# A change to a kernel

A Trainium2 kernel in Tile. Each change is traced through the code before it is run; then its result is given, and at the end why.

## The inputs

From the reference program:

~~~python
D_MODEL = 2048
BATCH = 1
SEQ = 256
DEPTH = 1
DEC_BATCH = 1
DEC_SEQ = 64
PAST_LEN = 512
CHUNK = 64
ATTN_WIDTH = 1024
SGU_WIDTH = 1024
HEAD_DIM = 64
N_HEADS = ATTN_WIDTH // HEAD_DIM
N_KV_HEADS = 2
GQA_GROUP = N_HEADS // N_KV_HEADS
WINDOW = 128
N_BAND = WINDOW // CHUNK
N_BUCKETS = 32
MAX_DISTANCE = 128
SGU_CHUNK = 128
SGU_GROUPS = 8
SGU_GROUP_CH = SGU_WIDTH // SGU_GROUPS
D_FF = 4 * D_MODEL
KV_WIDTH = N_KV_HEADS * HEAD_DIM
IN_WIDTH = ATTN_WIDTH + 2 * KV_WIDTH + 2 * SGU_WIDTH
EPS = 1e-6
NEG_INF = -1e30
kernel_name = 'hymba_swa_sink_gmlp_stream_step'
_drawn_inputs = setup_inputs
def setup_inputs(seed: int = 0) -> dict:
    key = jax.random.key(seed)
    ks = jax.random.split(key, 20)
    f32 = jnp.float32
    cache_len = min(WINDOW, PAST_LEN)
    def nrm(k, shape, scale):
        return jax.random.normal(k, shape, f32) * scale
    def gain(k, shape):
        return 1.0 + 0.05 * jax.random.normal(k, shape, f32)
    return {
        'x_prompt': nrm(ks[0], (BATCH, SEQ, D_MODEL), 1.0),
        'x_sample': nrm(ks[1], (DEC_BATCH, DEC_SEQ, D_MODEL), 1.0),
        'cache_attn_k': nrm(ks[2], (DEPTH, DEC_BATCH, cache_len, N_KV_HEADS, HEAD_DIM), 1.0),
        'cache_attn_v': nrm(ks[3], (DEPTH, DEC_BATCH, cache_len, N_KV_HEADS, HEAD_DIM), 1.0),
        'rel_bias_table': nrm(ks[4], (N_BUCKETS, N_HEADS), 0.5),
        'ln_mix_g': gain(ks[5], (DEPTH, D_MODEL)),
        'w_in': nrm(ks[6], (DEPTH, D_MODEL, IN_WIDTH), D_MODEL ** -0.5),
        'q_norm_g': gain(ks[7], (DEPTH, HEAD_DIM)),
        'k_norm_g': gain(ks[8], (DEPTH, HEAD_DIM)),
        'attn_sinks': nrm(ks[9], (DEPTH, N_KV_HEADS, GQA_GROUP), 0.5),
        'sgu_norm_g': gain(ks[10], (DEPTH, SGU_WIDTH)),
        'sgu_w': nrm(ks[11], (DEPTH, SGU_GROUPS, SGU_CHUNK, SGU_CHUNK), SGU_CHUNK ** -0.5),
        'sgu_b': 1.0 + 0.1 * jax.random.normal(ks[12], (DEPTH, SGU_GROUPS, SGU_CHUNK), f32),
        'out_norm_attn_g': gain(ks[13], (DEPTH, ATTN_WIDTH)),
        'out_norm_sgu_g': gain(ks[14], (DEPTH, SGU_WIDTH)),
        'w_out': nrm(ks[15], (DEPTH, ATTN_WIDTH + SGU_WIDTH, D_MODEL), (ATTN_WIDTH + SGU_WIDTH) ** -0.5),
        'ln_ffn_g': gain(ks[16], (DEPTH, D_MODEL)),
        'w_ffn_up': nrm(ks[17], (DEPTH, D_MODEL, D_FF), D_MODEL ** -0.5),
        'w_ffn_down': nrm(ks[18], (DEPTH, D_FF, D_MODEL), D_FF ** -0.5),
    }
def setup_inputs(seed=0):
    import zlib
    import numpy as np
    out = dict(_drawn_inputs(seed))
    spreads = {}
    factors = {'attn_sinks': 8.0}
    for name, (base, spread) in spreads.items():
        noise = np.random.default_rng([zlib.crc32(name.encode()), seed]).standard_normal(out[name].shape)
        drawn = base * np.exp(spread * noise) if base else spread * noise
        out[name] = __import__('jax').numpy.asarray(drawn.astype(out[name].dtype))
    for name, factor in factors.items():
        out[name] = (out[name] * factor).astype(out[name].dtype)
    return out
~~~

## The kernel

This version passes the check below.

~~~python
from contextlib import ExitStack, nullcontext
import concourse.bass as bass
import concourse.tile as tile
from concourse import mybir
from concourse._compat import with_exitstack
from concourse.masks import make_identity
F32 = mybir.dt.float32
F32R = mybir.dt.float32r
I32 = mybir.dt.int32
AF = mybir.ActivationFunctionType
ALU = mybir.AluOpType
AX = mybir.AxisListType
P = 128
T = 320
TP = 384
TT = [(0, 128), (128, 128), (256, 64)]
DM = 2048
KT = DM // P
DFF = 8192
FB = 16
EPS = 1e-6
GELU_A = 0.044715
GELU_S = 0.7978845608028654
HD = 64
@with_exitstack
def hymba_step_kernel(ctx: ExitStack, tc: tile.TileContext, i, o):
    nc = tc.nc
    const = ctx.enter_context(tc.tile_pool(name="const", bufs=1))
    actp = ctx.enter_context(tc.tile_pool(name="actp", bufs=2))
    wp = ctx.enter_context(tc.tile_pool(name="wp", bufs=3))
    sm = ctx.enter_context(tc.tile_pool(name="sm", bufs=2))
    phase1 = ExitStack()
    at = phase1.enter_context(tc.tile_pool(name="at", bufs=2))
    dram = ctx.enter_context(tc.tile_pool(name="dram", bufs=1, space=bass.MemoryType.DRAM))
    ps_acc = ctx.enter_context(tc.tile_pool(name="ps_acc", bufs=2, space=bass.MemoryType.PSUM))
    ps_sc = ctx.enter_context(tc.tile_pool(name="ps_sc", bufs=1, space=bass.MemoryType.PSUM))
    ps_m = ctx.enter_context(tc.tile_pool(name="ps_m", bufs=2, space=bass.MemoryType.PSUM))
    def misc():
        return ps_m.tile([P, 512], F32, name="misc", tag="misc")
    def score_bank(p, name="s_ps"):
        return ps_sc.tile([P, 512], F32, name=f"{name}{p}", tag=f"s{p}")
    def big(name):
        return actp.tile([P, KT, T], F32R, name=name, tag="A", bufs=2)
    def blk(name, shape, dt=F32):
        return actp.tile(shape, dt, name=name, tag="B", bufs=6)
    xv = i["xT"].rearrange("(kt p) t -> p kt t", p=P)
    xT = const.tile([P, KT, T], F32, name="xT")
    cols = const.tile([P, 58], F32, name="cols")
    g_mix, g_ffn = cols[:, 0:16], cols[:, 16:32]
    g_oa, g_os = cols[:, 32:40], cols[:, 40:48]
    g_q, g_k = cols[:, 48:49], cols[:, 49:50]
    g_sv = cols[:, 50:58]
    tab = const.tile([32, 16], F32, name="tab")
    oneh = sm.tile([32, 255], F32, name="oneh", tag="w1", bufs=3)
    nc.scalar.dma_start(out=cols, in_=i["cols"])
    idle = sm.tile([P, 256], F32, name="idle", tag="w1", bufs=3)
    nc.vector.memset(idle, 0.0)
    ident = const.tile([P, P], F32, name="ident")
    make_identity(nc, ident)
    nhalf = const.tile([P, 16], F32, name="nhalf")
    nc.vector.memset(nhalf, -0.5)
    warm = const.tile([P, 1], F32, name="warm")
    nc.scalar.activation(out=warm, in_=nhalf[:, 0:1], func=AF.Exp)
    warm_ps = misc()
    for _ in range(3):
        nc.tensor.matmul(out=warm_ps[:, 0:256], lhsT=idle[:, 0:128], rhs=idle[:, 0:256], start=True, stop=True)
    inv_1k = const.tile([P, 1], F32, name="inv_1k")
    nc.vector.memset(inv_1k, 1.0 / 1024)
    mean_dm = const.tile([P, P], F32R, name="mean_dm")
    nc.gpsimd.memset(mean_dm.bitcast(F32), 1.0 / DM)
    mean_1k = const.tile([P, P], F32R, name="mean_1k")
    nc.gpsimd.memset(mean_1k.bitcast(F32), 1.0 / 1024)
    mean_hd = const.tile([P, P], F32R, name="mean_hd")
    nc.gpsimd.memset(mean_hd.bitcast(F32), 0.0)
    for h in range(2):
        nc.gpsimd.memset(mean_hd[h * HD:(h + 1) * HD, h * HD:(h + 1) * HD].bitcast(F32), 1.0 / HD)
    hone = const.tile([P, 2], F32, name="hone")
    nc.vector.memset(hone, 0.0)
    nc.vector.memset(hone[0:HD, 0:1], 1.0)
    nc.vector.memset(hone[HD:P, 1:2], 1.0)
    loads, between, rests, steps, narrow, carry = [], [], [], [], [], []
    def load(out, in_):
        for o_, i_ in [(out, in_)] + [between.pop(0) for _ in range(min(4, len(between)))]:
            with tc.issue_after(loads[-1].ins) if loads else nullcontext():
                loads.append(nc.sync.dma_start(out=o_, in_=i_))
    def halves(raw, hi, lo, pinned=False):
        pin = tc.keep_in_program_order if pinned else lambda ins: ins
        return (pin(nc.scalar.activation(out=hi, in_=raw, func=AF.Copy)).ins,
                pin(nc.vector.tensor_tensor(out=lo, in0=raw, in1=hi.bitcast(F32), op=ALU.subtract)).ins)
    def w_tiles():
        return (wp.tile([P, 4, 256], F32R, name="w_hi", tag="w_hi", bufs=3),
                wp.tile([P, 4, 256], F32R, name="w_lo", tag="w_lo", bufs=3))
    def products(w, k0, nk, c0, ps, rh, rl, deep=None, between_pieces={}, halves_behind={}):
        wv = w.rearrange("(kt p) n -> p kt n", p=P)
        behind = carry.pop() if carry else None
        steps.clear()
        for a in range(0, nk, 4):
            raw = (deep or wp).tile([P, 4, 256], F32, name="w_raw", tag="w_raw")
            hi, lo = w_tiles()
            load(raw, wv[:, k0 + a:k0 + a + 4, c0:c0 + 256])
            with tc.issue_after(halves_behind[a // 4]()) if a // 4 in halves_behind else nullcontext():
                high, low = halves(raw, hi, lo)
            tail = isinstance(ps, list) and a + 4 == nk
            for k, g in [(k, g) for g in range(2) for k in range(4)] if tail else [(k, g) for k in range(4) for g in range(2)]:
                kk = a + k
                for x, (w_, r_) in enumerate(((hi, rh), (hi, rl), (lo, rh))):
                    out = ps[g][:, 0:T] if isinstance(ps, list) else ps[:, g, 0:T]
                    with tc.issue_after(behind) if behind else nullcontext():
                        mm = nc.tensor.matmul(out=out, lhsT=w_[:, k, g * P:(g + 1) * P], rhs=r_(kk),
                                              start=(kk == 0 and x == 0), stop=(kk == nk - 1 and x == 2))
            steps.append((high, low, mm.ins))
            if a // 4 in between_pieces:
                with tc.issue_after(mm.ins):
                    between_pieces[a // 4]()
                    behind = narrow[-1]
                if a + 4 == nk:
                    carry.append(behind)
    def sums(name):
        return sm.tile([P, T], F32, name=name, tag="ssq", bufs=2)
    def acc_tile():
        return ps_acc.tile([P, 2, 512], F32, name="acc", tag="acc")
    def product(w, k0, nk, c0, rh, rl, deep=None, apart=False, **kw):
        ps = [misc(), misc()] if apart else acc_tile()
        products(w, k0, nk, c0, ps, rh, rl, deep=deep, **kw)
        return ps
    def rstd_rows(sq, weight, eps):
        st = misc()
        for t in range(3):
            mm = nc.tensor.matmul(out=st[:, t:t + 1], lhsT=sq[:, t * P:(t + 1) * P], rhs=weight, start=True, stop=True)
        narrow.append(mm.ins)
        r = sm.tile([P, 3], F32, name="r_rows", tag="r_rows")
        nc.vector.tensor_scalar(out=r, in0=st[:, 0:3], scalar1=eps, scalar2=None, op0=ALU.add)
        rs = sm.tile([P, 3], F32, name="rs_rows", tag="rs_rows")
        nc.gpsimd.tensor_tensor(out=rs, in0=r, in1=nhalf[:, 0:3], op=ALU.pow)
        return rs
    def rstd(acc, mean, eps, out):
        hl = sm.tile([P, 2, T], F32R, name="n_hl", tag="w2", bufs=4)
        hi, lo = hl[:, 0], hl[:, 1]
        nc.scalar.activation(out=hi, in_=acc, func=AF.Copy)
        rests.append(nc.vector.tensor_tensor(out=lo, in0=acc, in1=hi.bitcast(F32), op=ALU.subtract).ins)
        ps = misc()
        nc.tensor.matmul(out=ps[:, 0:T], lhsT=mean, rhs=hi, start=True, stop=False)
        narrow.append(nc.tensor.matmul(out=ps[:, 0:T], lhsT=mean, rhs=lo, start=False, stop=True).ins)
        xt = sm.tile([P, 2, T], F32, name="n_xt", tag="w2", bufs=4)
        x, t = xt[:, 0], xt[:, 1]
        nc.vector.tensor_scalar(out=x, in0=ps[:, 0:T], scalar1=eps, scalar2=3e38, op0=ALU.add, op1=ALU.min)
        nc.vector.tensor_scalar(out=out.bitcast(I32), in0=x.bitcast(I32), scalar1=-0.5, scalar2=float(0x5F3759DF),
                                op0=ALU.mult, op1=ALU.add)
        for _ in range(3):
            nc.vector.tensor_tensor(out=t, in0=out, in1=out, op=ALU.mult)
            nc.vector.scalar_tensor_tensor(out=t, in0=t, scalar=-0.5, in1=x, op0=ALU.mult, op1=ALU.mult)
            nc.vector.scalar_tensor_tensor(out=out, in0=t, scalar=1.5, in1=out, op0=ALU.add, op1=ALU.mult)
        return out
    def spread(rs, out):
        bc = misc()
        for t, (t0, n) in enumerate(TT):
            mm = nc.tensor.matmul(out=bc[:, t0:t0 + n], lhsT=rs[:, t:t + 1].to_broadcast([P, P]),
                                  rhs=ident[:, 0:n], start=True, stop=True)
        narrow.append(mm.ins)
        nc.vector.tensor_copy(out=out, in_=bc[:, 0:T])
        return out
    def rstd_b(name):
        return sm.tile([P, T], F32, name=name, tag="rstd_b", bufs=2)
    def split(src, g, hi, lo, pinned=False):
        pin = tc.keep_in_program_order if pinned else lambda ins: ins
        pin(nc.scalar.activation(out=hi, in_=src, func=AF.Copy, scale=g))
        pin(nc.vector.scalar_tensor_tensor(out=lo, in0=src, scalar=g, in1=hi.bitcast(F32), op0=ALU.mult,
                                           op1=ALU.subtract))
    XH, XL = big("XH"), big("XL")
    xh, xl = (lambda k: XH[:, k]), (lambda k: XL[:, k])
    w_in = i["w_in"]
    qT = blk("qT", [P, 5, 8, 64])
    ao = blk("ao", [P, 8, T])
    kv_ps = acc_tile()
    q0_ps = [score_bank(g, "q0_ps") for g in range(2)]
    wv = w_in.rearrange("(kt p) n -> p kt n", p=P)
    for a, n in [(a, 1) for a in range(8)] + [(a, 2) for a in range(8, KT, 2)]:
        if a % 4 == 0:
            ahead = blk("w_first", [P, 2, 4, 256])
        raw = ahead[:, :, a % 4:a % 4 + n]
        load(xT[:, a:a + n], xv[:, a:a + n])
        for k in range(n if a else 0):
            load(raw[:, :, k], wv[:, a + k, 0:2048].rearrange("p (j c) -> p j c", j=2)[:, :, 0:256])
        for k in range(a, a + n):
            split(xT[:, k], g_mix[:, k:k + 1], XH[:, k], XL[:, k], pinned=True)
        hi, lo = [t.rearrange("p (j k) c -> p j k c", j=2)[:, :, 0:n] for t in w_tiles()]
        if a:
            high, low = halves(raw, hi, lo, pinned=True)
        else:
            for j in range(2):
                load(raw[:, j, 0], wv[:, 0, j * 1024:j * 1024 + 256])
                high, low = halves(raw[:, j, 0], hi[:, j, 0], lo[:, j, 0], pinned=True)
        for x, (w_, r_) in enumerate(((hi, xh), (hi, xl), (lo, xh))):
            for j, k, g in [(j, k, g) for j in range(2) for k in range(n) for g in range(2)]:
                ps = q0_ps[g] if j == 0 else kv_ps[:, g]
                mm = nc.tensor.matmul(out=ps[:, 0:T], lhsT=w_[:, j, k, g * P:(g + 1) * P], rhs=r_(a + k),
                                      start=(a + k == 0 and x == 0), stop=(a + k == KT - 1 and x == 2))
        steps.append((high, low, mm.ins))
        if a == 2:
            between.extend(((oneh, i["onehot"]), (tab, i["table"])))
        if a == 5:
            b_ps = misc()
            with tc.issue_after(mm.ins):
                nc.tensor.matmul(out=b_ps[0:16, 0:255], lhsT=tab, rhs=oneh, start=True, stop=True)
        if a == 7:
            b_row = sm.tile([16, 255], F32, name="b_row", tag="w1", bufs=3)
            with tc.issue_after(low):
                nc.vector.tensor_copy(out=b_row, in_=b_ps[0:16, 0:255])
            b_dram = dram.tile([16, 15, 255], F32, name="b_dram")
            nc.gpsimd.dma_start(out=b_dram, in_=b_row[:, None, :].to_broadcast([16, 15, 255]))
    kvx = blk("kvx", [P, 768])
    kn = kvx[:, 0:448]
    vT = kvx[:, 448:768]
    nc.sync.dma_start(out=kn[:, 256:384], in_=i["ckT"])
    kzv = blk("kzv", [P, 2176])
    kz = kzv[:, 0:896].rearrange("p (h k) -> p h k", h=2)
    vz = kzv[:, 896:1664].rearrange("p (x h d) -> p x h d", x=6, h=2)
    cv = i["cv"].rearrange("k (h d) -> k h d", h=2)
    vC = vz[:, 5]
    between.append((vC[0:96], cv[0:96]))
    sinks = at.tile([P, 8], F32, name="sinks", bufs=1)
    nc.sync.dma_start(out=sinks, in_=i["sinks"])
    sgb = at.tile([P, 8, P], F32, name="sgb", bufs=1)
    wsT = at.tile([P, 8, P], F32, name="wsT", bufs=1)
    bias = at.tile([P, 2, 4, 192], F32, name="bias", bufs=1)
    HS = 15 * 255
    for hh in range(2):
        for p in range(2):
            for j in range(4):
                src = bass.AP(tensor=b_dram.tensor, offset=b_dram.offset + (4 * j + 2 * hh + p) * HS + 63,
                              ap=[[247, 8], [254, 8], [1, 192]])
                between.append((bias[hh * HD:(hh + 1) * HD, p, j], src))
    between.append((sgb.rearrange("p g i -> p (g i)"), i["sgu_b"].to_broadcast([P, 1024])))
    between.append((wsT, i["sgu_wT"]))
    ssq2 = sm.tile([P, 2, T], F32, name="ssq2", tag="w2", bufs=4)
    for k in range(0, KT, 2):
        sq = sm.tile([P, 2, T], F32, name="sq2", tag="w2", bufs=4) if k else ssq2
        with tc.issue_after(steps[min(8 + k // 2, 11)][0]):
            nc.scalar.activation(out=sq, in_=xT[:, k:k + 2], func=AF.Square)
        if k:
            nc.vector.tensor_tensor(out=ssq2, in0=ssq2, in1=sq, op=ALU.add)
    ssq = sums("ssq")
    nc.vector.tensor_tensor(out=ssq, in0=ssq2[:, 0], in1=ssq2[:, 1], op=ALU.add)
    kv = sm.tile([P, 2, T], F32, name="kv", tag="w2", bufs=4)
    with tc.issue_after(steps[-1][0]):
        nc.scalar.activation(out=kv, in_=kv_ps[:, :, 0:T], func=AF.Copy)
    rk, rx = rstd_b("rk"), rstd_b("rx")
    rq = at.tile([P, 4, 10], F32, name="rq", bufs=1)
    def evict_q(g, q_ps):
        qg = qT[:, :, 2 * g:2 * g + 2]
        rx_b = rx.rearrange("p (b t) -> p b t", b=5)
        if g == 0:
            for a in range(2):
                nc.vector.tensor_tensor(out=qg[:, :, a], in0=q_ps[a][:, 0:T].rearrange("p (b t) -> p b t", b=5),
                                        in1=rx_b, op=ALU.mult)
        else:
            nc.vector.tensor_tensor(out=qg.rearrange("p b a t -> p a b t"),
                                    in0=q_ps[:, :, 0:T].rearrange("p a (b t) -> p a b t", b=5),
                                    in1=rx_b[:, None].to_broadcast([P, 2, 5, 64]), op=ALU.mult)
        sq = sm.tile([P, 5, 2, 64], F32, name="qsq", tag="w2", bufs=4)
        nc.scalar.activation(out=sq, in_=qg, func=AF.Square)
        return sq
    def norm_q(g, sq):
        st = misc()
        for b in range(5):
            mm = nc.tensor.matmul(out=st[:, 2 * b:2 * b + 2], lhsT=sq[:, b].rearrange("p a t -> p (a t)"), rhs=hone,
                                  start=True, stop=True)
        narrow.append(mm.ins)
        r = at.tile([P, 10], F32, name="r_q", tag="r_q")
        nc.vector.tensor_scalar(out=r, in0=st[:, 0:10], scalar1=HD * EPS, scalar2=None, op0=ALU.add)
        nc.gpsimd.tensor_tensor(out=rq[:, g], in0=r, in1=nhalf[:, 0:10], op=ALU.pow)
    vn = {t0: vz[:, x] for x, t0 in enumerate((0, 96, 64, 160, 224))}
    def values(*xs):
        for x in xs:
            t0, n = ((0, 128), (96, 96), (64, 96), (160, 96), (224, 96))[x]
            vps = misc()
            narrow.append(nc.tensor.transpose(out=vps[0:n, 0:P], in_=vT[:, t0:t0 + n], identity=ident).ins)
            nc.vector.tensor_copy(out=vn[t0][0:n], in_=vps[0:n, 0:P].rearrange("k (h d) -> k h d", h=2))
    q1_ps = product(w_in, 0, KT, 256, xh, xl, between_pieces={0: lambda: rstd(ssq, mean_dm, EPS, rx)},
                    halves_behind={2: lambda: rests[-1]})
    zk = kv[:, 0]
    nc.vector.tensor_tensor(out=zk, in0=zk, in1=rx, op=ALU.mult)
    nc.vector.tensor_tensor(out=vT, in0=kv[:, 1], in1=rx, op=ALU.mult)
    ksq = sums("ksq")
    nc.scalar.activation(out=ksq, in_=zk, func=AF.Square)
    q0_sq = evict_q(0, q0_ps)
    q1_sq = []
    def first_norms():
        rstd(ksq, mean_hd, EPS, rk)
        norm_q(0, q0_sq)
        q1_sq.append(evict_q(1, q1_ps))
    def keys():
        for dst, c in ((kn[:, 0:256], slice(0, 256)), (kn[:, 384:448], slice(256, 320))):
            nc.vector.scalar_tensor_tensor(out=dst, in0=zk[:, c], scalar=g_k, in1=rk[:, c], op0=ALU.mult, op1=ALU.mult)
        for h in range(2):
            hs = slice(h * HD, (h + 1) * HD)
            nc.vector.tensor_scalar(out=kz[hs, h], in0=kn[hs], scalar1=g_q[hs], scalar2=None, op0=ALU.mult)
        nc.gpsimd.dma_start(out=kz[HD:P, 0], in_=kz[0:HD, 0])
        nc.gpsimd.dma_start(out=kz[0:HD, 1], in_=kz[HD:P, 1])
        nc.gpsimd.dma_start(out=o["kpT"], in_=kn[:, 128:256])
        nc.gpsimd.dma_start(out=o["ksT"], in_=kn[:, 384:448])
        nc.gpsimd.dma_start(out=o["vpT"], in_=vT[:, 128:256])
        nc.gpsimd.dma_start(out=o["vsT"], in_=vT[:, 256:320])
        values(0, 1)
    q2_ps = product(w_in, 0, KT, 512, xh, xl,
                    between_pieces={0: first_norms, 1: lambda: norm_q(1, q1_sq[0]), 2: keys,
                                    3: lambda: values(2, 3)})
    q2_sq = evict_q(2, q2_ps)
    blocks = [
        (0, 0, 64, 128, [(vn[0], 128)]),
        (64, 0, 128, 64, [(vn[0], 128)]),
        (128, 0, 192, 0, [(vn[0], 96), (vn[96], 96)]),
        (192, 64, 192, 0, [(vn[64], 96), (vn[160], 96)]),
        (256, 256, 192, 0, [(vC, 96), (vn[224], 96)]),
    ]
    sinks_pj = sinks.rearrange("x (p j) -> x p j", p=2)
    units = [(b, kv) for kv in range(2) for b in range(5)]
    probs, turned = {}, {}
    room = blk("vnat", [P, 2560])
    vnat = room[:, 0:2048].rearrange("p (t c) -> p t c", t=2)
    pts = [kzv[:, 1664:2176], room[:, 2048:2560]]
    def scores(u):
        blk_, kv = units[u]
        q0, k0, nk, b0, parts = blocks[blk_]
        js = slice(2 * kv, 2 * kv + 2)
        s_ps = [score_bank(p) for p in range(2)]
        for j in range(2):
            a = 2 * (2 * kv + j)
            for p in range(2):
                hs = slice(p * HD, (p + 1) * HD)
                mm = nc.tensor.matmul(out=s_ps[p][:, j * nk:(j + 1) * nk],
                                      lhsT=qT[hs, blk_, a:a + 2].rearrange("p a t -> p (a t)"),
                                      rhs=kz[hs, kv, k0:k0 + nk], start=True, stop=True)
        narrow.append(mm.ins)
        s = at.tile([P, 2, 2, 192], F32, name="s", tag="s", bufs=3)
        if nk < P:
            nc.gpsimd.memset(s[:, :, :, nk:P], 0.0)
        for p in range(2):
            for j in range(2):
                c = 2 * blk_ + p
                nc.vector.scalar_tensor_tensor(out=s[:, p, j, 0:nk], in0=s_ps[p][:, j * nk:(j + 1) * nk],
                                               scalar=rq[:, 2 * kv + j, c:c + 1],
                                               in1=bias[:, p, 2 * kv + j, b0:b0 + nk], op0=ALU.mult, op1=ALU.add)
        m = at.tile([P, 2, 2], F32, name="m", tag="m")
        nc.vector.tensor_reduce(out=m, in_=s[:, :, :, 0:nk], axis=AX.X, op=ALU.max)
        sk = sinks_pj[:, :, js]
        nc.vector.tensor_tensor(out=m, in0=m, in1=sk, op=ALU.max)
        nm = at.tile([P, 2, 2], F32, name="nm", tag="nm")
        nc.vector.tensor_scalar(out=nm, in0=m, scalar1=-1.0, scalar2=None, op0=ALU.mult)
        es = at.tile([P, 2, 2], F32, name="es", tag="es")
        nc.vector.tensor_tensor(out=es, in0=sk, in1=m, op=ALU.subtract)
        nc.scalar.activation(out=es, in_=es, func=AF.Exp)
        den = at.tile([P, 2, 2], F32, name="den", tag="den")
        for p in range(2):
            for j in range(2):
                nc.scalar.activation(out=s[:, p, j, 0:nk], in_=s[:, p, j, 0:nk], func=AF.Exp, bias=nm[:, p, j:j + 1],
                                     accum_out=den[:, p, j:j + 1])
        nc.vector.tensor_tensor(out=den, in0=den, in1=es, op=ALU.add)
        nc.vector.reciprocal(out=den, in_=den)
        nc.gpsimd.tensor_tensor(out=s[:, :, :, 0:nk], in0=s[:, :, :, 0:nk],
                                in1=den[:, :, :, None].to_broadcast([P, 2, 2, nk]), op=ALU.mult)
        probs[u] = s
    def turn(u):
        s, parts = probs.pop(u), blocks[units[u][0]][4]
        turned[u] = []
        for x, (v, n) in enumerate(parts):
            c = sum(n_ for _, n_ in parts[:x])
            pt = pts[x]
            pt_ps = misc()
            for p in range(2):
                for j in range(2):
                    mm = nc.tensor.transpose(out=pt_ps[0:n, (2 * p + j) * P:(2 * p + j + 1) * P],
                                             in_=s[:, p, j, c:c + n], identity=ident)
            nc.vector.tensor_copy(out=pt[0:n], in_=pt_ps[0:n])
            turned[u].append((pt, v, n))
        narrow.append(mm.ins)
    def values_of(u):
        blk_, kv = units[u]
        q0, parts = blocks[blk_][0], turned.pop(u)
        o_ps = score_bank(0, "o_ps") if u > 6 else misc()
        for x, (pt, v, n) in enumerate(parts):
            for p in range(2):
                mm = nc.tensor.matmul(out=o_ps[p * HD:(p + 1) * HD, 0:256], lhsT=v[0:n, kv],
                                      rhs=pt[0:n, p * 256:(p + 1) * 256], start=(x == 0), stop=(x == len(parts) - 1))
        narrow.append(mm.ins)
        nc.scalar.activation(out=ao[:, 4 * kv:4 * kv + 4, q0:q0 + 64],
                             in_=o_ps[:, 0:256].rearrange("p (a q) -> p a q", a=4), func=AF.Copy)
    def attend(i):
        for stage, u in ((values_of, i - 3), (scores, i), (turn, i - 2)):
            if 0 <= u < 10:
                with tc.issue_after(narrow[-1]):
                    stage(u)
    def last_values_part():
        values(4)
        nc.gpsimd.dma_start(out=vn[224][0:32], in_=cv[96:P])
    q3_ps = product(w_in, 0, KT, 768, xh, xl,
                    between_pieces={0: last_values_part, 1: lambda: (norm_q(2, q2_sq), attend(0)), 3: lambda: attend(1)})
    q3_sq = evict_q(3, q3_ps)
    def add_square(acc, src, first):
        if first:
            nc.scalar.activation(out=acc[:, 0:T], in_=src, func=AF.Square)
        else:
            sq = sm.tile([P, T], F32, name="sq", tag="w1", bufs=3)
            nc.scalar.activation(out=sq, in_=src, func=AF.Square)
            nc.gpsimd.tensor_tensor(out=acc[:, 0:T], in0=acc[:, 0:T], in1=sq, op=ALU.add)
    def gelu2(ps, out):
        z = sm.tile([P, 2, T], F32, name="z", tag="w2", bufs=4)
        nc.vector.tensor_tensor(out=z, in0=ps[:, :, 0:T], in1=rx[:, None, :].to_broadcast([P, 2, T]), op=ALU.mult)
        c = sm.tile([P, 2, T], F32, name="gc", tag="w2", bufs=4)
        nc.scalar.activation(out=c, in_=z, func=AF.Square)
        nc.vector.tensor_scalar(out=c, in0=c, scalar1=GELU_A, scalar2=1.0, op0=ALU.mult, op1=ALU.add)
        nc.gpsimd.tensor_tensor(out=c, in0=c, in1=z, op=ALU.mult)
        nc.scalar.activation(out=c, in_=c, func=AF.Tanh, scale=GELU_S)
        nc.vector.scalar_tensor_tensor(out=out, in0=c, scalar=1.0, in1=z, op0=ALU.add, op1=ALU.mult)
    gv = blk("gv", [P, 8, T])
    def sums_rows(name):
        t = at.tile([P, TP], F32, name=name, tag="ssq_rows", bufs=1)
        nc.gpsimd.memset(t[:, T:TP], 0.0)
        return t
    acc_v = sums_rows("acc_v")
    for g in range(4):
        v_ps = product(w_in, 0, KT, 2304 + g * 256, xh, xl, between_pieces={
            1: lambda: (norm_q(3, q3_sq) if g == 0 else None, attend(2 * g + 2)), 3: lambda: attend(2 * g + 3)})
        gelu2(v_ps, gv[:, 2 * g:2 * g + 2])
        for a in range(2 * g, 2 * g + 2):
            add_square(acc_v, gv[:, a], a == 0)
            nc.gpsimd.tensor_scalar(out=gv[:, a], in0=gv[:, a], scalar1=g_sv[:, a:a + 1], scalar2=None, op0=ALU.mult)
    nc.gpsimd.memset(wsT[HD:P, :, 0:HD], 0.0)
    vnat_s = at.tile([P, 1024], F32, name="vnat_s", bufs=1)
    nc.gpsimd.memset(vnat_s[HD:P], 0.0)
    rv = []
    def banks(n):
        return [misc() if x < 2 else score_bank(3 - x, "g_ps") for x in range(n)]
    def by_rows(*ths):
        for (t, h), vps in zip(ths, banks(len(ths))):
            t0, n = TT[t]
            for a in range(4):
                mm = nc.tensor.transpose(out=vps[0:n, a * P:(a + 1) * P], in_=gv[:, 4 * h + a, t0:t0 + n],
                                         identity=ident)
            dst = vnat[:, t] if t < 2 else vnat_s[0:HD]
            nc.scalar.activation(out=dst[:, h * 512:(h + 1) * 512], in_=vps[0:n], func=AF.Copy,
                                 scale=rv[0][0:n, t:t + 1])
        narrow.append(mm.ins)
        if ths[-1] == (2, 1):
            nc.gpsimd.dma_start(out=o["sgu_v"], in_=vnat_s[0:HD])
    def spatial(*gs):
        for g, sp_ps in zip(gs, banks(len(gs))):
            cs = slice(g * P, (g + 1) * P)
            for b in range(2):
                nc.tensor.matmul(out=sp_ps[:, b * P:(b + 1) * P], lhsT=vnat[:, b, cs], rhs=wsT[:, g], start=True,
                                 stop=True)
            mm = nc.tensor.matmul(out=sp_ps[:, 256:T], lhsT=vnat_s[:, cs], rhs=wsT[:, g, 0:HD], start=True, stop=True)
            nc.vector.tensor_tensor(out=gv[:, g, 0:256].rearrange("p (b i) -> p b i", b=2),
                                    in0=sp_ps[:, 0:256].rearrange("p (b i) -> p b i", b=2),
                                    in1=sgb[:, g, None, :].to_broadcast([P, 2, P]), op=ALU.add)
            nc.vector.tensor_tensor(out=gv[:, g, 256:T], in0=sp_ps[:, 256:T], in1=sgb[:, g, 0:HD], op=ALU.add)
        narrow.append(mm.ins)
    def rows_norm():
        rv.append(rstd_rows(acc_v, inv_1k, 4 * EPS))
    acc_s = sums("acc_s")
    rs_a, rm_a = [], rstd_b("rm_a")
    u_pieces = {
        0: {1: lambda: attend(10), 3: lambda: attend(11)},
        1: {0: rows_norm, 1: lambda: (attend(12), by_rows((0, 0), (1, 0), (2, 0))),
            2: lambda: by_rows((0, 1), (1, 1), (2, 1)), 3: lambda: spatial(0, 1, 2, 3)},
        2: {1: lambda: spatial(4, 5, 6, 7)},
        3: {0: lambda: rs_a.append(rstd_rows(acc_a, inv_1k, EPS)), 2: lambda: spread(rs_a[0], rm_a)}}
    gus = {}
    def gate(g):
        sp = gv[:, 2 * g:2 * g + 2]
        nc.vector.scalar_tensor_tensor(out=sp, in0=sp, scalar=0.5, in1=gus[g], op0=ALU.mult, op1=ALU.mult)
        for a in range(2 * g, 2 * g + 2):
            add_square(acc_s, gv[:, a], a == 0)
            nc.scalar.activation(out=SH[:, a], in_=gv[:, a], func=AF.Copy, scale=g_os[:, a:a + 1])
    for g in range(4):
        u_ps = product(w_in, 0, KT, 1280 + g * 256, xh, xl, between_pieces=u_pieces.get(g, {}))
        if g == 0:
            acc_a = sums_rows("acc_a")
            AH, AL = blk("AH", [P, 8, T], F32R), blk("AL", [P, 8, T], F32R)
        for x in range(2):
            a, (high, low, _) = 2 * g + x, steps[2 * x + 1]
            with tc.issue_after(high), tc.issue_after(low):
                split(ao[:, a], g_oa[:, a:a + 1], AH[:, a], AL[:, a])
        for x, a in enumerate(range(3 * g, min(3 * g + 3, 8))):
            with tc.issue_after(steps[x][0]):
                add_square(acc_a, ao[:, a], a == 0)
        if g:
            if g == 1:
                SH = blk("SH", [P, 8, T], F32R)
            gate(g - 1)
        gus[g] = sm.tile([P, 2, T], F32, name="gu", tag="w2", bufs=4)
        gelu2(u_ps, gus[g])
    gate(3)
    phase1.close()
    wf = ctx.enter_context(tc.tile_pool(name="wf", bufs=7))
    SL = blk("SL", [P, 8, T], F32R)
    H2H, H2L = big("H2H"), big("H2L")
    acc_x = sums("acc_x")
    rm_s = rstd_b("rm_s")
    for half, (hi, lo, rm) in enumerate(((AH, AL, rm_a), (SH, SL, rm_s))):
        for g in range(8):
            ps = product(i["w_out"], 8 * half, 8, g * 256, lambda k: hi[:, k], lambda k: lo[:, k], wf)
            t = sm.tile([P, 2, T], F32, name="to", tag="w2", bufs=4)
            nc.vector.tensor_tensor(out=t, in0=ps[:, :, 0:T], in1=rm[:, None, :].to_broadcast([P, 2, T]), op=ALU.mult)
            x1 = xT[:, 2 * g:2 * g + 2]
            nc.vector.tensor_tensor(out=x1, in0=x1, in1=t, op=ALU.add)
            if half == 0:
                with tc.issue_after(steps[0][1]):
                    nc.vector.scalar_tensor_tensor(out=SL[:, g], in0=gv[:, g], scalar=g_os[:, g:g + 1],
                                                   in1=SH[:, g].bitcast(F32), op0=ALU.mult, op1=ALU.subtract)
            if half == 0 and g == 2:
                rstd(acc_s, mean_1k, EPS, rm_s)
            if half == 1:
                for k in range(2 * g, 2 * g + 2):
                    split(xT[:, k], g_ffn[:, k:k + 1], H2H[:, k], H2L[:, k])
                    add_square(acc_x, xT[:, k], k == 0)
    r2 = rstd(acc_x, mean_dm, EPS, rstd_b("r2"))
    hh_, hl_ = (lambda k: H2H[:, k]), (lambda k: H2L[:, k])
    yv = o["yT"].rearrange("(kt p) t -> p kt t", p=P)
    nb = DFF // (FB * P)
    for b in range(nb):
        FH = [blk(f"FH{h}", [P, 8, T], F32R) for h in range(2)]
        FL = [blk(f"FL{h}", [P, 8, T], F32R) for h in range(2)]
        for g in range(FB // 2):
            ps = product(i["w_up"], 0, KT, (b * FB + 2 * g) * P, hh_, hl_, wf)
            t = sm.tile([P, 2, T], F32, name="tf", tag="w2", bufs=4)
            nc.vector.scalar_tensor_tensor(out=t, in0=ps[:, :, 0:T], scalar=0.0, in1=r2[:, None, :].to_broadcast([P, 2, T]),
                                           op0=ALU.max, op1=ALU.mult)
            nc.scalar.activation(out=t, in_=t, func=AF.Square)
            fs = slice(2 * (g % 4), 2 * (g % 4) + 2)
            fh, fl = FH[g // 4][:, fs], FL[g // 4][:, fs]
            nc.scalar.activation(out=fh, in_=t, func=AF.Copy)
            nc.vector.tensor_tensor(out=fl, in0=t, in1=fh.bitcast(F32), op=ALU.subtract)
        fh_, fl_ = (lambda k: FH[k // 8][:, k % 8]), (lambda k: FL[k // 8][:, k % 8])
        for g in range(8):
            last, end = b == nb - 1, b == nb - 1 and g == 7
            ps = product(i["w_down"], b * FB, FB, g * 256, fh_, fl_, wf, apart=end)
            parts = [(slice(2 * g, 2 * g + 2), slice(0, T), ps[:, :, 0:T])] if not end else \
                [(2 * g, slice(0, T), ps[0][:, 0:T])] + \
                [(2 * g + 1, c, ps[1][:, c]) for c in (slice(0, T // 2), slice(T // 2, T))]
            for a, c, p in parts:
                nc.vector.tensor_tensor(out=xT[:, a, c], in0=xT[:, a, c], in1=p, op=ALU.add)
                if last:
                    nc.sync.dma_start(out=yv[:, a, c], in_=xT[:, a, c])
def _onehot():
    import numpy as np
    lo = [0, 1, 2, 3, 4, 5, 6, 7, 8, 12, 16, 23, 32, 46, 64, 91]
    e = np.zeros((32, 255), np.float32)
    for m in range(255):
        n = 191 - m
        b = max(x for x in range(16) if lo[x] <= abs(n))
        e[b + (16 if n < 0 else 0), m] = 1.0
    return e
_OUTS = {"yT": [2048, 320], "kpT": [128, 128], "ksT": [128, 64], "vpT": [128, 128], "vsT": [128, 64],
         "sgu_v": [64, 1024]}
def kernel(**inputs):
    import numpy as np
    import concourse.bacc as _bacc
    from concourse.bass_utils import run_bass_kernel_spmd as _run
    f = {k: np.asarray(v) for k, v in inputs.items()}
    c = np.ascontiguousarray
    def col(g, n):
        return g.reshape(n, 128).T
    sink = f["attn_sinks"][0].reshape(4, 2, 2)
    feeds = {
        "xT": c(np.concatenate([f["x_prompt"][0], f["x_sample"][0]], 0).T),
        "cols": c(np.concatenate([
            col(f["ln_mix_g"][0], 16), col(f["ln_ffn_g"][0], 16),
            col(f["out_norm_attn_g"][0], 8), col(f["out_norm_sgu_g"][0], 8),
            np.tile(f["q_norm_g"][0], 2)[:, None], np.tile(f["k_norm_g"][0], 2)[:, None],
            col(f["sgu_norm_g"][0], 8)], 1)),
        "ckT": c(f["cache_attn_k"][0, 0].reshape(128, 128).T),
        "cv": c(f["cache_attn_v"][0, 0].reshape(128, 128)),
        "sinks": c(np.repeat(sink.transpose(1, 2, 0).reshape(2, 8), 64, 0)),
        "onehot": _onehot(),
        "table": c(f["rel_bias_table"]),
        "sgu_b": c(f["sgu_b"][0].reshape(1, 1024)),
        "sgu_wT": c(f["sgu_w"][0].transpose(2, 0, 1)),
        "w_in": c(f["w_in"][0]),
        "w_out": c(f["w_out"][0]),
        "w_up": c(f["w_ffn_up"][0]),
        "w_down": c(f["w_ffn_down"][0]),
    }
    nc = _bacc.Bacc("TRN2", target_bir_lowering=False, num_devices=1)
    i = {k: nc.dram_tensor("in_" + k, v.shape, mybir.dt.from_np(v.dtype), kind="ExternalInput").ap()
         for k, v in feeds.items()}
    o = {k: nc.dram_tensor("out_" + k, s, F32, kind="ExternalOutput").ap() for k, s in _OUTS.items()}
    with tile.TileContext(nc, schedule_with_timeline_sim=True) as tc:
        hymba_step_kernel(tc, i, o)
    r = _run(nc, [{"in_" + k: v for k, v in feeds.items()}], core_ids=[0]).results[0]
    g = {k: np.asarray(r["out_" + k]) for k in _OUTS}
    y = c(g["yT"].T)
    def heads(a):
        return c(a.T).reshape(1, 1, a.shape[1], 2, 64)
    return (y[0:256].reshape(1, 256, 2048), y[256:320].reshape(1, 64, 2048),
            heads(g["kpT"]), heads(g["vpT"]), heads(g["ksT"]), heads(g["vsT"]),
            g["sgu_v"].reshape(1, 1, 64, 1024))
~~~

## The check

Each version is built for the chip and then run in the instruction-level simulator with its race detector on. The run must end, and the outputs must be finite and agree with the reference within bounds. A version can fail by a data race, a semaphore race, a deadlock, NaN or inf, wrong values, a read of memory that it has not written, or a refusal by the build. The simulator fills memory that was never written with NaN and refuses most reads of bytes that still belong to an earlier tile. Tile gives a tile its slot at its first write; tiles of one tag take their slots in the order in which the code first writes them, while other ready work may be reordered; a deadlock over slots is found when the kernel is built.

## Change 1, to the kernel above

~~~diff
--- before.py
+++ after.py
@@ -212,12 +212,11 @@
     kn = kvx[:, 0:448]
     vT = kvx[:, 448:768]
     nc.sync.dma_start(out=kn[:, 256:384], in_=i["ckT"])
-    kzv = blk("kzv", [P, 2176])
+    kzv = blk("kzv", [P, 2432])
     kz = kzv[:, 0:896].rearrange("p (h k) -> p h k", h=2)
     vz = kzv[:, 896:1664].rearrange("p (x h d) -> p x h d", x=6, h=2)
     cv = i["cv"].rearrange("k (h d) -> k h d", h=2)
-    vC = vz[:, 5]
-    between.append((vC[0:96], cv[0:96]))
+    between.append((vz[:, 5], cv))
     sinks = at.tile([P, 8], F32, name="sinks", bufs=1)
     nc.sync.dma_start(out=sinks, in_=i["sinks"])
     sgb = at.tile([P, 8, P], F32, name="sgb", bufs=1)
@@ -269,13 +268,19 @@
         r = at.tile([P, 10], F32, name="r_q", tag="r_q")
         nc.vector.tensor_scalar(out=r, in0=st[:, 0:10], scalar1=HD * EPS, scalar2=None, op0=ALU.add)
         nc.gpsimd.tensor_tensor(out=rq[:, g], in0=r, in1=nhalf[:, 0:10], op=ALU.pow)
-    vn = {t0: vz[:, x] for x, t0 in enumerate((0, 96, 64, 160, 224))}
+    v0, v64, v128, v192, v256, vC = (vz[:, x] for x in range(6))
     def values(*xs):
         for x in xs:
-            t0, n = ((0, 128), (96, 96), (64, 96), (160, 96), (224, 96))[x]
+            v, t0, twice = ((v0, 0, False), (v64, 64, False), (v128, 128, True), (v192, 192, True), (v256, 256, True))[x]
             vps = misc()
-            narrow.append(nc.tensor.transpose(out=vps[0:n, 0:P], in_=vT[:, t0:t0 + n], identity=ident).ins)
-            nc.vector.tensor_copy(out=vn[t0][0:n], in_=vps[0:n, 0:P].rearrange("k (h d) -> k h d", h=2))
+            for h in range(2 if twice else 1):
+                if twice:
+                    mm = nc.tensor.matmul(out=vps[h * HD:(h + 1) * HD, 0:P], lhsT=vT[:, t0:t0 + HD], rhs=ident,
+                                          start=True, stop=True)
+                else:
+                    mm = nc.tensor.transpose(out=vps[:, 0:P], in_=vT[:, t0:t0 + P], identity=ident)
+            narrow.append(mm.ins)
+            nc.vector.tensor_copy(out=v, in_=vps[:, 0:P].rearrange("k (h d) -> k h d", h=2))
     q1_ps = product(w_in, 0, KT, 256, xh, xl, between_pieces={0: lambda: rstd(ssq, mean_dm, EPS, rx)},
                     halves_behind={2: lambda: rests[-1]})
     zk = kv[:, 0]
@@ -307,21 +312,22 @@
                                     3: lambda: values(2, 3)})
     q2_sq = evict_q(2, q2_ps)
     blocks = [
-        (0, 0, 64, 128, [(vn[0], 128)]),
-        (64, 0, 128, 64, [(vn[0], 128)]),
-        (128, 0, 192, 0, [(vn[0], 96), (vn[96], 96)]),
-        (192, 64, 192, 0, [(vn[64], 96), (vn[160], 96)]),
-        (256, 256, 192, 0, [(vC, 96), (vn[224], 96)]),
+        (0, 0, 64, 128, v0, None),
+        (64, 0, 128, 64, v0, None),
+        (128, 0, 192, 0, v0, v128),
+        (192, 64, 192, 0, v64, v192),
+        (256, 256, 192, 0, vC, v256),
     ]
     sinks_pj = sinks.rearrange("x (p j) -> x p j", p=2)
     units = [(b, kv) for kv in range(2) for b in range(5)]
-    probs, turned = {}, {}
+    probs = {}
     room = blk("vnat", [P, 2560])
     vnat = room[:, 0:2048].rearrange("p (t c) -> p t c", t=2)
-    pts = [kzv[:, 1664:2176], room[:, 2048:2560]]
+    pts = [(kzv[:, 1664:2176], kzv[:, 2176:2432]),
+           (room[:, 2048:2560], at.tile([P, 256], F32, name="pt1", bufs=1))]
     def scores(u):
         blk_, kv = units[u]
-        q0, k0, nk, b0, parts = blocks[blk_]
+        q0, k0, nk, b0 = blocks[blk_][0:4]
         js = slice(2 * kv, 2 * kv + 2)
         s_ps = [score_bank(p) for p in range(2)]
         for j in range(2):
@@ -360,41 +366,55 @@
         nc.gpsimd.tensor_tensor(out=s[:, :, :, 0:nk], in0=s[:, :, :, 0:nk],
                                 in1=den[:, :, :, None].to_broadcast([P, 2, 2, nk]), op=ALU.mult)
         probs[u] = s
-    def turn(u):
-        s, parts = probs.pop(u), blocks[units[u][0]][4]
-        turned[u] = []
-        for x, (v, n) in enumerate(parts):
-            c = sum(n_ for _, n_ in parts[:x])
-            pt = pts[x]
-            pt_ps = misc()
+    def attend(i):
+        t, v = i - 2, i - 3
+        if 0 <= t < 10:
+            (p0, p1), s = pts[t % 2], probs.pop(t)
+            first = misc()
+            with tc.issue_after(narrow[-1]):
+                for p in range(2):
+                    for j in range(2):
+                        mm = nc.tensor.transpose(out=first[:, (2 * p + j) * P:(2 * p + j + 1) * P],
+                                                 in_=s[:, p, j, 0:P], identity=ident)
+            nc.vector.tensor_copy(out=p0, in_=first)
+            narrow.append(mm.ins)
+        two = 0 <= t < 10 and blocks[units[t][0]][5] is not None
+        if two or 0 <= v < 10:
+            second = misc()
+        if two:
+            with tc.issue_after(narrow[-1]):
+                for p in range(2):
+                    for j in range(2):
+                        mm = nc.tensor.matmul(out=second[j * HD:(j + 1) * HD, p * P:(p + 1) * P],
+                                              lhsT=s[:, p, j, P:192], rhs=ident, start=True, stop=True)
+            narrow.append(mm.ins)
+        if 0 <= v < 10:
+            values_of(v, second[:, 256:512])
+        if two:
+            nc.vector.tensor_copy(out=p1, in_=second[:, 0:256])
+        if i < 10:
+            with tc.issue_after(narrow[-1]):
+                scores(i)
+    def values_of(u, o_ps):
+        blk_, kv = units[u]
+        q0, va, vb = (blocks[blk_][x] for x in (0, 4, 5))
+        p0, p1 = pts[u % 2]
+        with tc.issue_after(narrow[-1]):
             for p in range(2):
-                for j in range(2):
-                    mm = nc.tensor.transpose(out=pt_ps[0:n, (2 * p + j) * P:(2 * p + j + 1) * P],
-                                             in_=s[:, p, j, c:c + n], identity=ident)
-            nc.vector.tensor_copy(out=pt[0:n], in_=pt_ps[0:n])
-            turned[u].append((pt, v, n))
-        narrow.append(mm.ins)
-    def values_of(u):
-        blk_, kv = units[u]
-        q0, parts = blocks[blk_][0], turned.pop(u)
-        o_ps = score_bank(0, "o_ps") if u > 6 else misc()
-        for x, (pt, v, n) in enumerate(parts):
-            for p in range(2):
-                mm = nc.tensor.matmul(out=o_ps[p * HD:(p + 1) * HD, 0:256], lhsT=v[0:n, kv],
-                                      rhs=pt[0:n, p * 256:(p + 1) * 256], start=(x == 0), stop=(x == len(parts) - 1))
+                mm = nc.tensor.matmul(out=o_ps[p * HD:(p + 1) * HD], lhsT=va[:, kv], rhs=p0[:, p * 256:(p + 1) * 256],
+                                      start=True, stop=vb is None)
+        if vb is not None:
+            with tc.issue_after(mm.ins):
+                for p in range(2):
+                    for j in range(2):
+                        js = slice(j * HD, (j + 1) * HD)
+                        mm = nc.tensor.matmul(out=o_ps[p * HD:(p + 1) * HD, j * P:(j + 1) * P], lhsT=vb[js, kv],
+                                              rhs=p1[js, p * P:(p + 1) * P], start=False, stop=True)
         narrow.append(mm.ins)
         nc.scalar.activation(out=ao[:, 4 * kv:4 * kv + 4, q0:q0 + 64],
-                             in_=o_ps[:, 0:256].rearrange("p (a q) -> p a q", a=4), func=AF.Copy)
-    def attend(i):
-        for stage, u in ((values_of, i - 3), (scores, i), (turn, i - 2)):
-            if 0 <= u < 10:
-                with tc.issue_after(narrow[-1]):
-                    stage(u)
-    def last_values_part():
-        values(4)
-        nc.gpsimd.dma_start(out=vn[224][0:32], in_=cv[96:P])
+                             in_=o_ps.rearrange("p (a q) -> p a q", a=4), func=AF.Copy)
     q3_ps = product(w_in, 0, KT, 768, xh, xl,
-                    between_pieces={0: last_values_part, 1: lambda: (norm_q(2, q2_sq), attend(0)), 3: lambda: attend(1)})
+                    between_pieces={0: lambda: values(4), 1: lambda: (norm_q(2, q2_sq), attend(0)), 3: lambda: attend(1)})
     q3_sq = evict_q(3, q3_ps)
     def add_square(acc, src, first):
         if first:
~~~

### Trace

1. The hunks, in order.
- `kzv` grows from 2176 to 2432 columns (tag B). The cache load now fills all 128 partitions of `vz[:, 5]`.
- `values` fills five 128-partition value tiles. `v0` and `v64` come from a transpose. `v128`, `v192` and `v256` come from two matmuls against `ident` into the partition halves of a `misc()` bank.
- `blocks` carries `va`, `vb`. `pts` becomes two pairs (`p0` of 512 columns, `p1` of 256), with a new tile `pt1` in pool `at`.
- `attend` now holds the turn, with `misc()` tiles `first` and `second`. `values_of` writes `second[:, 256:512]` with new matmuls on partition halves.
- `last_values_part` and its DMA go, and `values(4)` stays.

2. Space. Tag B is sized by its largest tile, 2560 fp32 (`room`, `ao`), and 2432 is below that. `pt1` adds 1 KiB per partition. The growth is small and the total is not summed. It stays a minor build risk.

3. `values`. For x=0, `vT[:, 0:128]` is transposed, and for x=1, `vT[:, 64:192]`. For x=2, 3, 4, `lhsT=vT[:, t0:t0+64]` has K=128 and M=64, with output at partitions 0 and 64. At x=4 the columns are 256:320, inside `vT`'s 320. Each matmul has `start=True` and writes its own quadrants, so all 128 partitions are written before `tensor_copy`. The row tile is the same and the column tiles differ, which is legal within one bank. `vC` is loaded through `between`, which each `load` drains four entries at a time, long before unit 4.

4. Key-to-value mapping. Block 2 (k0=0, nk=192): keys 0:128 use `v0` and 128:192 use `v128`. Block 3 (k0=64): `v64` holds tokens 64:192 and `v192` holds 192:256. Block 4 (k0=256): `kn[:, 256:384]` is the cache, matched by `vC`, and `kn[:, 384:448]` is tokens 256:320, matched by `v256`. Block 0 has nk=64, and `s[..., nk:P]` is zeroed by the memset in `scores`. The arithmetic agrees. The removed DMA only patched `vn[224][0:32]`, which no longer exists.

5. Are `pts` overwritten early? `attend(i)` writes `pts[(i-2)%2]` and reads `pts[(i-3)%2]`, the other pair. The last reader of the written pair, `values_of(i-4)`, sits in `attend(i-1)`. At i=12, t=10 skips the turn and v=9 reads `pts[1]`, written at i=11. `p1` is written when `two` holds for t, and it is read only when `vb` is set for that same unit. `pt1` is first written at t=3 (i=5) and first read at i=6. `room[:, 2048:2560]` is first written at t=1, as unit-level use did before. Every read has its writer.

6. `misc` slots (bufs=2). `first` is freed by its `tensor_copy`, and `second` by the ScalarE copy into `ao` and the copy into `p1`. None of these needs a later `misc()` tile. `attend(12)` takes only `second`, after which `by_rows` takes two `misc()` tiles, and the second of them merely waits for the copy into `ao`. No cycle forms.

7. Do the written-bits of `second` survive? At i=5 (t=3, v=2), the turn matmuls write columns 0:256 with `start=True`, clearing bits on their quadrants. `issue_after(narrow[-1])` then places the `va` matmuls behind them. The Trainium skill, "PSUM — Partial Sum Buffer", states that a first matmul clears bits and not data, over the bank on the quadrants written. So the turned data in 0:256 stays readable. For p=0 the `va` matmul clears quadrants 0-1 and sets columns 256:512, and p=1 does the same on quadrants 2-3. The `vb` matmuls with `start=False` follow both through `issue_after(mm.ins)` and add where bits are set. As far as the written-bits go, the accumulation is sound.

8. Two readers of `second`. ScalarE reads columns 256:512 and VectorE reads 0:256, on all quadrants of one bank. They are two engines within one tile, and Tile's bank tracking serializes such a pair. This suspicion closes.

9. The `vb` matmuls, run by hand for u=2, kv=0. The lines are `lhsT=vb[js, kv]`, `rhs=p1[js, p*P:(p+1)*P]`, `out=o_ps[p*HD:(p+1)*HD, j*P:(j+1)*P]`.
- p=0, j=0: operands start at partition 0, tile (0,0), output partitions 0:64, columns 256:384.
- p=0, j=1: operands start at partition 64, tile (64,0), output partitions 0:64, columns 384:512.
- p=1, j=0: tile (0,64), partitions 64:128, columns 256:384.
- p=1, j=1: tile (64,64), partitions 64:128, columns 384:512.

The layout is right in value: `p1` partitions `j*64` onward hold keys for column group j, and `vb` holds the values twice. But the first two matmuls come from row tiles 0 and 64 and write the same bank in quadrants 0-1. The last two do so in quadrants 2-3.

10. Is anything ordering that pair? The Trainium skill, "TensorE: Matmul & The Clock Gate", states that matmuls on distinct row groups run concurrently, starting a few nanoseconds apart. In-order start and end therefore does not keep them apart. The PSUM page already cited states that different row tiles must not access one bank at the same time, that software must synchronize them, and that disjoint columns of the bank still collide. Tile gives two TensorE instructions queue order only, and `issue_after` adds a NoSync edge, not a wait. `scores` shows the safe form: `hs` picks the row tile and `score_bank(p)` gives each its own bank. In the removed `values_of` all operands started at partition 0. Here both row tiles target `second`, and no semaphore lies between them. This is an unordered bank conflict.

11. When is it met? `vb` is set for units 2, 3, 4, 7, 8 and 9. The first is `values_of(2)` in `attend(5)`, during the v product with g=1. It does not depend on the schedule, because the four matmuls have no synchronizing edge under any order.

12. Remaining operands. The turn matmuls use `lhsT=s[:, p, j, P:192]` with K=128 and M=64, written since nk=192 whenever `two` holds, and all use row tile 0. All writes to PSUM are fp32 from TensorE. Each VectorE copy has one PSUM input. GpSimd touches no PSUM. `o_ps.rearrange` on 256 columns gives [128, 4, 64], matching `ao`.

13. Weighing. Mapping, slots, written-bits and first writers all close. The 1 KiB growth is a small, unconfirmed build risk. The fault present on every schedule is the pair of TensorE writes from row tiles 0 and 64 into one bank and quadrant of `second`. The build is expected to succeed, and the race detector is expected to report a PSUM bank conflict at the `vb` matmuls of unit 2.

Verdict before the run: it fails with a data race (chance of passing: 8 in 100).

### Result

The version failed with a data race.

~~~text
PsumBankConflict: PSUM bank conflict (core 0): PE WRITE(misc_1408) and the earlier PE WRITE(misc_1408) both use PSUM bank 7, partitions 0-31, and nothing orders them: the earlier instruction is PE instruction #759 and engine PE is only synchronized with PE instructions through #696. PSUM collision: two Tensor Engine matmuls from different row tiles (stationary operands at SBUF partitions 0 and 64, tiling mode 64x64) write the same PSUM bank quadrant (partitions 0-63 and 0-63) without ordering. The PE array runs different row tiles of one tiling mode concurrently; on trn2 this is NRT error 1004 (PSUM_COLLISION) at 4 or more fp32 columns per matmul and silently wrong sums at 1-2 columns.
Prior Instruction I-1415 :  PE Matmult out=[dt.float32@misc_1408_set+256:[[512, 64], [1, 128]]] in=[dt.float32@kzv_439_set+2176:[[2432, 64], [1, 128]], dt.float32@kzv_439_set+1152:[[2432, 64], [1, 64]]] start_tensor_calc=False stop_tensor_calc=True tile_size=(64, 64) tile_position=(0, 0) 
Current Instruction I-1416 :  PE Matmult out=[dt.float32@misc_1408_set+384:[[512, 64], [1, 128]]] in=[dt.float32@kzv_439_set+157824:[[2432, 64], [1, 128]], dt.float32@kzv_439_set+156800:[[2432, 64], [1, 64]]] start_tensor_calc=False stop_tensor_calc=True tile_size=(64, 64) tile_position=(64, 0) 
~~~

## Trying a fix

Steps 9 and 10 found this fault. The message names I-1415 at tile_position (0, 0) and I-1416 at (64, 0), writing `misc_1408` columns 256 and 384 in bank 7. The j = 1 sums need another bank, `va` product included. `score_bank(1)` is free between two `scores` calls and supplies it.

~~~diff
--- before.py
+++ after.py
@@ -400,8 +400,11 @@
         q0, va, vb = (blocks[blk_][x] for x in (0, 4, 5))
         p0, p1 = pts[u % 2]
+        outs = (o_ps[:, 0:P], score_bank(1, "o_ps")[:, 0:P])
         with tc.issue_after(narrow[-1]):
             for p in range(2):
-                mm = nc.tensor.matmul(out=o_ps[p * HD:(p + 1) * HD], lhsT=va[:, kv], rhs=p0[:, p * 256:(p + 1) * 256],
-                                      start=True, stop=vb is None)
+                for j in range(2):
+                    mm = nc.tensor.matmul(out=outs[j][p * HD:(p + 1) * HD], lhsT=va[:, kv],
+                                          rhs=p0[:, (2 * p + j) * P:(2 * p + j + 1) * P],
+                                          start=True, stop=vb is None)
         if vb is not None:
             with tc.issue_after(mm.ins):
@@ -409,9 +412,11 @@
                     for j in range(2):
                         js = slice(j * HD, (j + 1) * HD)
-                        mm = nc.tensor.matmul(out=o_ps[p * HD:(p + 1) * HD, j * P:(j + 1) * P], lhsT=vb[js, kv],
+                        mm = nc.tensor.matmul(out=outs[j][p * HD:(p + 1) * HD], lhsT=vb[js, kv],
                                               rhs=p1[js, p * P:(p + 1) * P], start=False, stop=True)
         narrow.append(mm.ins)
-        nc.scalar.activation(out=ao[:, 4 * kv:4 * kv + 4, q0:q0 + 64],
-                             in_=o_ps.rearrange("p (a q) -> p a q", a=4), func=AF.Copy)
+        for j in range(2):
+            a = 4 * kv + 2 * j
+            nc.scalar.activation(out=ao[:, a:a + 2, q0:q0 + 64],
+                                 in_=outs[j].rearrange("p (a q) -> p a q", a=2), func=AF.Copy)
     q3_ps = product(w_in, 0, KT, 768, xh, xl,
                     between_pieces={0: lambda: values(4), 1: lambda: (norm_q(2, q2_sq), attend(0)), 3: lambda: attend(1)})
~~~

Row tile 0 now writes only `second`, and row tile 64 only the score bank. Each bank gets one `start=True` per output half before its `vb` products, so the sums keep their written-bits. No PSUM bank is added. The new tile of tag `s1` waits for the readers of the previous scores and is freed by a ScalarE copy before the next `scores`, which forms no visible cycle. A second conflict, hidden so far, is the main remaining risk. Chance of passing: 85 in 100.

The patched version passed the check.

The pass confirms that the conflict is gone and the values agree; the patched version was not run on a chip. It cures the fault. It gives up the single 256-column `va` product and single ScalarE copy, and `scores(i)` waits for the `score_bank(1)` copy. "Row tile 0 now writes only `second`" holds for `vb` alone: `va` writes both banks. "one `start=True`" omits the turn matmuls in `second`.

## Why change 1 failed

The rule that decides the case stands in the message and in the Trainium skill, "PSUM — Partial Sum Buffer": different row tiles of one tiling mode must not write one bank quadrant unordered. These matmuls write 128 fp32 columns each, at or above the 4 at which error 1004 is raised, so a chip would meet the fault too. Before the change, `values_of` started every operand at partition 0, so its matmuls shared one row tile.

The trace in hindsight. Steps 9 to 11 decided it: they hold on the two tiles, the missing wait and unit 2.

Step 5 is false in one clause: "first written at t=1, as unit-level use did before". The old `turn` indexed `pts[x]` by part, so `room[:, 2048:2560]` was first written for unit 2, in `attend(4)`; the change moves that to `attend(3)`.

The failing run already settled the space doubt of step 2 and the slot question of step 6, since the kernel was built. The patched version's pass bears out the mapping of step 4. It also bears out that the turned data of step 7 survives the later `start=True` matmuls, and that the two readers of step 8 raise no conflict.

To carry over. When a change makes matmul operands start at different partitions (here 0 and 64), list each matmul's row tile, output bank and quadrants. Different row tiles of one tiling mode that write the same quadrants of one bank need separate banks, or a real wait or an explicit drain between them, because disjoint columns and issue order do not separate them.
